# A change to a kernel

A Trainium2 kernel in raw Bass. Each change is traced through the code before it is run; then its result is given, and at the end why.

## The inputs

From the reference program:

~~~python
D_MODEL = 2048
BATCH = 1
SEQ = 1024
DEPTH = 1
MIX_WIDTH = D_MODEL
LRU_WIDTH = MIX_WIDTH // 2
LRU_BLOCKS = 8
LRU_BLOCK_DIM = LRU_WIDTH // LRU_BLOCKS
CONV_WIDTH = 4
LRU_C = 8.0
ATT_WIDTH = MIX_WIDTH - LRU_WIDTH
ATT_HEADS = 8
HEAD_DIM = ATT_WIDTH // ATT_HEADS
KV_LATENT = 256
IDX_HEADS = 16
IDX_DIM = 64
INDEX_TOPK = 256
Q_BLOCK = 128
REL_BUCKETS = 32
REL_MAX_DIST = 128
EPS = 1e-6
IN_SIZES = (
    LRU_WIDTH,
    LRU_WIDTH,
    ATT_HEADS * HEAD_DIM,
    KV_LATENT,
    ATT_WIDTH,
    IDX_HEADS * IDX_DIM,
    IDX_DIM,
    IDX_HEADS,
)
IN_COLS = sum(IN_SIZES)
IN_SPLITS = tuple(int(v) for v in np.cumsum(IN_SIZES)[:-1])
kernel_name = "hymba_rglru_dsa_hybrid"
_drawn_inputs = setup_inputs
def setup_inputs(seed: int = 0) -> dict:
    key = jax.random.key(seed)
    ks = jax.random.split(key, 20)
    f32 = jnp.float32
    nrm = lambda k, shape, scale: jax.random.normal(k, shape, f32) * scale
    a0 = jax.random.uniform(ks[9], (DEPTH, LRU_WIDTH), f32, 0.9, 0.999)
    s0 = a0 ** (1.0 / LRU_C)
    lam = jnp.log(s0) - jnp.log1p(-s0)
    return {
        "x": nrm(ks[0], (BATCH, SEQ, D_MODEL), 1.0),
        "norm_g": 1.0 + nrm(ks[1], (DEPTH, D_MODEL), 0.02),
        "w_in": nrm(ks[2], (DEPTH, D_MODEL, IN_COLS), D_MODEL ** -0.5),
        "conv_w": nrm(ks[3], (DEPTH, CONV_WIDTH, LRU_WIDTH), CONV_WIDTH ** -0.5),
        "conv_b": nrm(ks[4], (DEPTH, LRU_WIDTH), 0.01),
        "lru_wa": nrm(ks[5], (DEPTH, LRU_BLOCKS, LRU_BLOCK_DIM, LRU_BLOCK_DIM), LRU_BLOCK_DIM ** -0.5),
        "lru_ba": nrm(ks[6], (DEPTH, LRU_WIDTH), 0.01),
        "lru_wx": nrm(ks[7], (DEPTH, LRU_BLOCKS, LRU_BLOCK_DIM, LRU_BLOCK_DIM), LRU_BLOCK_DIM ** -0.5),
        "lru_bx": nrm(ks[8], (DEPTH, LRU_WIDTH), 0.01),
        "lru_lambda": lam,
        "ckv_norm_g": 1.0 + nrm(ks[10], (DEPTH, KV_LATENT), 0.02),
        "idx_k_norm_g": 1.0 + nrm(ks[11], (DEPTH, IDX_DIM), 0.02),
        "idx_k_norm_b": nrm(ks[12], (DEPTH, IDX_DIM), 0.01),
        "w_uk": nrm(ks[13], (DEPTH, ATT_HEADS, HEAD_DIM, KV_LATENT), HEAD_DIM ** -0.5),
        "w_uv": nrm(ks[14], (DEPTH, ATT_HEADS, KV_LATENT, HEAD_DIM), KV_LATENT ** -0.5),
        "w_out": nrm(ks[15], (DEPTH, MIX_WIDTH, D_MODEL), MIX_WIDTH ** -0.5),
        "rel_bias": nrm(ks[16], (REL_BUCKETS, ATT_HEADS), 0.5),
        "final_norm_g": 1.0 + nrm(ks[17], (D_MODEL,), 0.02),
    }
def setup_inputs(seed=0):
    import zlib
    import numpy as np
    out = dict(_drawn_inputs(seed))
    spreads = {}
    factors = {'norm_g': 4.841,
     'conv_b': 10.77,
     'lru_ba': 64.0,
     'lru_bx': 64.0,
     'ckv_norm_g': 8.0,
     'idx_k_norm_g': 8.0,
     'idx_k_norm_b': 8.0,
     'final_norm_g': 8.002}
    for name, (base, spread) in spreads.items():
        noise = np.random.default_rng([zlib.crc32(name.encode()), seed]).standard_normal(out[name].shape)
        drawn = base * np.exp(spread * noise) if base else spread * noise
        out[name] = __import__('jax').numpy.asarray(drawn.astype(out[name].dtype))
    for name, factor in factors.items():
        out[name] = (out[name] * factor).astype(out[name].dtype)
    return out
~~~

## The kernel

This version passes the check below. Parts that the changes do not touch are left out, as marked.

~~~python
import math
from contextlib import ExitStack
import concourse.bass as bass
from concourse import mybir
F32 = mybir.dt.float32
F32R = mybir.dt.float32r
BF16 = mybir.dt.bfloat16
ALU = mybir.AluOpType
ACT = mybir.ActivationFunctionType
AX = mybir.AxisListType
ds = bass.ds
P = 128
D = 2048
S = 1024
KT = D // P
QB = S // P
LRU = 1024
G = LRU // P
CONV = 4
NH = 8
# ... lines 21 to 35 left out
T_KW, T_C, T_QI, T_LRU, T_ATT = 0, 1, 3, 11, 27
TILES = 43
PARS = (CONV + 4) * G + CT + 2
XB = 4
WARM = 36
AHEAD = 3
FIRST_SCORED = TOPK // P
UNITS = 2 * (QB - FIRST_SCORED)
# ... lines 44 to 47 left out
FULL = sum((q + 1) * P for q in range(QB))
OFF = [P * q * (q + 1) // 2 for q in range(QB)]
# ... lines 50 to 80 left out
def layer(nc, a, out):
    x, w_in, w_out = a["x"][0], a["w_in"][0], a["w_out"][0]
    yh_d = nc.dram_tensor("y_hi_dram", [G, P, S], F32).ap()
    yl_d = nc.dram_tensor("y_lo_dram", [G, P, S], F32).ap()
    qh_d = nc.dram_tensor("q_hi_dram", [NH, P, S], F32).ap()
    ql_d = nc.dram_tensor("q_lo_dram", [NH, P, S], F32).ap()
    gate_d = nc.dram_tensor("gate_dram", [NH, P, S], F32).ap()
# ... lines 88 to 94 left out
    ctx = ExitStack()
    with ctx:
        def sem(name):
            return ctx.enter_context(nc.semaphore(name))
        def alloc(stack):
            return lambda name, shape, dt=F32: stack.enter_context(nc.sbuf_tensor(name, shape, dt))
        sb = alloc(ctx)
# ... lines 102 to 104 left out
        sums = sb("sums", [P, QB, 3])
# ... lines 106 to 111 left out
        pw = ExitStack()
        sW = alloc(pw)
        w_nat = sW("w_nat", [P, QB, IH])
        par_t = sW("par_t", [P, PARS + 4])
        conv_w = par_t[:, 0:CONV * G].rearrange("p (j g) -> p j g", g=G)
        lru_p = par_t[:, CONV * G:(CONV + 4) * G].rearrange("p (k g) -> p k g", g=G)
        c_g = par_t[:, PARS - 4:PARS - 2]
        k_gb = par_t[0:ID, PARS - 2:PARS]
        decay = sW("decay", [P, 2, G])
        sp_t = sW("sp_t", [P, 5, G])
        pw.close()
        wk_hi = sb("wk_hi", [P, CT, HD], F32R)
        ph = ExitStack()
        sbp = alloc(ph)
# ... lines 126 to 128 left out
        p0 = ExitStack()
        s0 = alloc(p0)
# ... lines 131 to 140 left out
        p0.close()
        scores = sbp("scores", [P, SCORED])
        pb = ExitStack()
        sB = alloc(pb)
        ki_hi = sB("ki_hi", [P, S], F32R)
        ki_lo = sB("ki_lo", [P, S], F32R)
        pa = ExitStack()
        sA = alloc(pa)
        kw_sb = sA("kw_sb", [KW, S])
        k_t = sA("k_t", [ID, S])
        c_sb = sA("c_sb", [P, CT, S])
        c_sq = sA("c_sq", [P, CT, S])
        c_rs = sA("c_rs", [P, S])
        ones_k = sA("ones_k", [ID, ID])
        ones_c = sA("ones_c", [P, P])
        pa.close()
        stack_a1 = sB("stack_a1", [P, S], F32R)
        stack_b1 = sB("stack_b1", [P, S], F32R)
        stack_a0 = sB("stack_a0", [P, S], F32R)
        stack_b0 = sB("stack_b0", [P, S], F32R)
        relu = [sB(f"relu{i}", [P, S]) for i in range(2)]
        stack_a, stack_b = [stack_a0, stack_a1], [stack_b0, stack_b1]
        pb.close()
        pc = ExitStack()
        sC = alloc(pc)
# ... lines 166 to 171 stand in the diff
        pu.close()
        pu = ExitStack()
        q_out_hi = alloc(pu)("q_out_hi", [P, S], F32R)
        pu.close()
        av = sC("av", [P, S])
        ig = sC("ig", [P, S])
        pu = ExitStack()
        sU = alloc(pu)
        wk0_hi = sU("wk0_hi", [P, NH * CT // 2, HD], F32R)
        wk0_lo = sU("wk0_lo", [P, NH * CT // 2, HD], F32R)
        pu.close()
        pu = ExitStack()
        wuv = alloc(pu)("wuv", [P, PAIRS, CT, 2, HD])
        pu.close()
        pu = ExitStack()
        wuv_lo = alloc(pu)("wuv_lo", [P, PAIRS, CT, 2, HD], F32R)
        pu.close()
        xc = sC("xc", [P, S])
        pu = ExitStack()
        xc_hi = alloc(pu)("xc_hi", [P, S], F32R)
        pu.close()
# ... lines 193 to 201 stand in the diff
        mask_at = 4 * (3 * PIECES * PK * P + SCORED + 6 * S + 2 * P)
        pu = ExitStack()
        wuk = alloc(pu)("wuk", [P, NH, C])
        pu.close()
        pu = ExitStack()
        sU = alloc(pu)
        wk1_hi = sU("wk1_hi", [P, NH * CT // 2, HD], F32R)
        wk1_lo = sU("wk1_lo", [P, NH * CT // 2, HD], F32R)
        pu.close()
        pu = ExitStack()
        wuv_hi = alloc(pu)("wuv_hi", [P, PAIRS, CT, 2, HD], F32R)
        pu.close()
        wuk_hi, wuk_lo = [wk0_hi, wk1_hi], [wk0_lo, wk1_lo]
        mask = sC("mask", [P, FULL], BF16)
        wg_hi = sC("wg_hi", [P, 2, P], F32R)
        wg_lo = sC("wg_lo", [P, 2, P], F32R)
        top8 = sC("top8", [P, QB, 8])
        pc.close()
        ph.close()
        ph = ExitStack()
        s3 = alloc(ph)
        pu = ExitStack()
        c_t = alloc(pu)("c_t", [P, CT, S])
        pu.close()
        vP1 = s3("vP1", [P, QB, 2, HD])
        k_hi = s3("k_hi", [P, S], F32R)
        k_lo = s3("k_lo", [P, S], F32R)
        vP0 = s3("vP0", [P, QB, 2, HD])
# ... lines 230 to 241 left out
        before = 4 * (2 * CT * S + 4 * S + 21 * P + 14 * 2 * P + 4 * P + 2 * P + 2 * P + 5 * CT * HD)
# ... lines 243 to 246 left out
        ph.close()
        ph = ExitStack()
        s4 = alloc(ph)
# ... lines 250 to 268 left out
        ph.close()
        latent = slice(G - CT, G)
        c_hi, c_lo = hT_hi[:, latent, :], hT_lo[:, latent, :]
        PS = [ctx.enter_context(nc.psum_tensor(f"ps{i}", [P, S], F32)) for i in range(4)]
        PJ, X = PS[0:2], PS[2:4]
        PROB_AT = [15 * P, 16 * P, 18 * P, 8 * P, 0, 15 * P, 8 * P, 0]
        prob = [prob_sb[:, PROB_AT[q]:PROB_AT[q] + (q + 1) * P] for q in range(QB)]
# ... lines 276 to 293 left out
        wuk_st = [sem("wuk_st0"), sem("wuk_st1")]
# ... lines 295 to 297 left out
        wuv_st = sem("wuv_st")
# ... lines 299 to 303 left out
        x_rest = [sem(f"x_rest{i}") for i in range(QB - XB)]
# ... lines 305 to 316 left out
        pj_free = [sem("pj_free0"), sem("pj_free1")]
# ... lines 318 to 352 left out
        y_hi_s = sem("y_hi_s")
        y_lo_s = sem("y_lo_s")
        y_hi_st = sem("y_hi_st")
        y_lo_st = sem("y_lo_st")
# ... lines 357 to 359 left out
        q_lo_st = sem("q_lo_st")
        gate_st = sem("gate_st")
# ... lines 362 to 404 left out
        def projected(par, rows):
            return PJ[par][rows, :].rearrange("p (n s) -> p n s", s=NT)[:, :, 0:IXN]
# ... lines 407 to 411 left out
        def w_rows(c0, n):
            v = w_in.rearrange("(j k p) e -> j p k e", j=PIECES, p=P)
            return [v[j, :, :, ds(c0, n)] for j in range(PIECES)]
        block = ctx.enter_context(nc.Block())
        @block.sync
        def _(sp):
# ... lines 418 to 441 left out
            for name, n, m in [("conv_w", CONV * G, P), ("conv_b", G, P), ("lru_ba", G, P), ("lru_bx", G, P),
                               ("lru_lambda", G, P), ("ckv_norm_g", CT, P), ("idx_k_norm_g", 1, ID),
# ... lines 444 to 459 left out
            with sp.Fori(0, 5) as i:
# ... lines 461 to 464 left out
            def gate_loads(g):
                sp.wait_ge(gates_mm, g + 1)
                sp.dma_start(w_gates[:, 0, :], a["lru_wa"][0, ds(g, 1)].rearrange("o i j -> (o i) j")
                             ).then_inc(gw_in, 16)
                sp.dma_start(w_gates[:, 1, :], a["lru_wx"][0, ds(g, 1)].rearrange("o i j -> (o i) j")
# ... lines 470 to 472 left out
            gate_loads(0)
            def y_stores(g):
                sp.wait_ge(y_hi_s, g + 1)
                sp.dma_start(yh_d[ds(g, 1)].rearrange("o p s -> (o p) s"), y_hi[:, :].bitcast(F32)).then_inc(y_hi_st, 16)
                sp.wait_ge(y_lo_s, g + 1)
                sp.dma_start(yl_d[ds(g, 1)].rearrange("o p s -> (o p) s"), y_lo[:, :].bitcast(F32)).then_inc(y_lo_st, 16)
            with sp.Fori(1, G) as g:
                lru_loads(g)
                gate_loads(g)
                y_stores(g - 1)
            def att_loads(h):
                weights(T_ATT + 2 * h, COL_Q + h * P)
                weights(T_ATT + 1 + 2 * h, COL_GB + h * P)
            def q_stores(h):
                sp.wait_ge(pj_free[1], h + T_ATT // 2 + 2)
                sp.dma_start(qh_d[ds(h, 1)].rearrange("o p s -> (o p) s"), q_out_hi[:, :].bitcast(F32)).then_inc(q_hi_st, 16)
# ... lines 489 to 495 stand in the diff
            att_loads(1)
            q_stores(0)
            gate_store(0)
            for k in range(2):
                sp.wait_ge(wuk_lo_s, k + 1)
                for dst, src in ((wkh_d, wuk_hi[k]), (wkl_d, wuk_lo[k])):
                    sp.dma_start(dst[k * NH // 2:(k + 1) * NH // 2].rearrange("h c t d -> c h t d"),
                                 src[:, :, :].bitcast(F32).rearrange("c (h t) d -> c h t d", t=CT)).then_inc(wuk_st[k], 16)
            sp.wait_ge(wuk_st[0], 32)
            for h in range(NH):
                sp.dma_start(wuv[:, h // 2, :, h % 2, :], a["w_uv"][0, h].rearrange("(t p) d -> p t d", p=P)
                             ).then_inc(wuv_in, 16)
            att_loads(2)
            q_stores(1)
            gate_store(1)
            sp.wait_ge(wuv_lo_s, 1)
# ... lines 512 to 528 stand in the diff
            def tb_load(h):
                src = bias_d[h:h + 1, P - 1:P - 1 + P * (BR - 1)].rearrange("o (p m) -> (o p) m", p=P)[:, 0:2 * P]
                sp.dma_start(tb[h % 2][:, :], src).then_inc(tb_ld[h % 2], 16)
            def y_loads(g, landed):
                for dst, src in ((hT_hi, yh_d), (hT_lo, yl_d)):
                    sp.dma_start(dst[:, g, :].bitcast(F32), src[g]).then_inc(landed, 16)
# ... lines 535 to 546 stand in the diff
            sp.wait_ge(bias_st, 16)
            tb_load(0)
            gate_store(NH - 1)
            sp.wait_ge(y_hi_st, 16 * (G + 1))
            sp.wait_ge(y_lo_st, 16 * (G + 1))
            sp.wait_ge(w_used, 4 * (TILES - 1) + G // PK + 4)
            def head_loads(h):
                sp.wait_ge(k_mm_s, 2 * h + 2)
                wk_loads(h + 1)
                sp.wait_ge(lg_mm, 8 * h + 4)
                q_loads(h + 1, 0)
                if h > 0:
                    sp.wait_ge(lg_used, 8 * h)
                tb_load(h + 1)
                if h == 0:
                    sp.wait_ge(v_mm_s, 4)
                    wv_loads(1)
                if h < G - CT:
                    y_loads(h, y_ld)
                if h in (1, 3):
                    sp.wait_ge(v_mm_s, 2 * h + 6)
                    wv_loads((h + 3) // 2)
# ... lines 569 to 573 left out
            def out_weights(cg, chunk, js=range(OP)):
                for j in js:
                    sp.wait_ge(wo_lo_s, 8 * cg + j + 1)
                    sp.dma_start(wo_raw[j % 4], v_out[j, :, :, ds(chunk * OC, OC)]
# ... lines 578 to 582 left out
            for g in range(G - CT, G):
# ... lines 584 to 605 left out
            with sp.Fori(1, OCH) as c:
# ... lines 607 to 623 left out
        def _(pool):
# ... lines 625 to 635 left out
            def scale_kw(j):
                pool.wait_ge(w_in_s[j], 16)
                part = w_raw[:, j, :, 0:KW]
                nc.gpsimd.tensor_tensor(part, part, gain(j, KW), ALU.mult).then_inc(kw_g_s, 1)
# ... lines 640 to 650 left out
                    scale_kw(j + 1)
                cut_kw(j)
            def low(t):
                for j in range(PIECES):
                    part = w_raw[:, j, :, :]
                    pool.wait_ge(w_in_s[j], 16 * t + 16)
                    nc.gpsimd.tensor_tensor(part, part, gain(j, P), ALU.mult).then_inc(w_g_s, 1)
                    pool.wait_ge(w_hi_s, 4 * t + j + 1)
                    nc.gpsimd.tensor_tensor(w_lo[:, j, :, :], part, w_hi[:, j, :, :].bitcast(F32), ALU.subtract
                                            ).then_inc(w_lo_s, 1)
            def low_y(g):
                pool.wait_ge(y_hi_s, g + 1)
                nc.gpsimd.tensor_tensor(y_lo[:, :], sg[:, :], y_hi[:, :].bitcast(F32), ALU.subtract).then_inc(y_lo_s, 1)
            with pool.Fori(1, T_LRU + 2) as t:
                low(t)
            with pool.Fori(1, G) as g:
                low(g * 2 + T_LRU)
# ... lines 668 to 675 stand in the diff
            pool.wait_ge(gate_st, 16 * (NH + 1))
            def low_out(c, js):
                for j in js:
                    pool.wait_ge(wo_hi_s, 8 * c + j + 1)
                    nc.gpsimd.tensor_tensor(wo_lo[j % 2][:, :, :], wo_raw[j % 4],
                                            wo_hi[j % 2][:, :, :].bitcast(F32), ALU.subtract).then_inc(wo_lo_s, 1)
            def gate_loads(h, last=False):
                for r in range(4):
                    pool.wait_ge(o_used, 4 * h + r + 3)
                    pool.dma_start(gate[:, r % 2, :], gate_d[ds(h, 1), :, 2 * r * P:2 * (r + 1) * P].rearrange(
                        "o p s -> (o p) s")).then_inc(gate_ld[r % 2], 16)
                    if last and r == 1:
                        low_out(0, [0])
            for h in range(NH):
                gate_loads(h, last=(h == NH - 1))
            pool.wait_ge(lg_mm, 8 * NH)
            low_out(0, [1])
            with pool.Fori(0, CHUNKS - 3) as c:
# ... lines 694 to 701 left out
        def _(act):
            nc.scalar.sem_inc(ix_relu, 2)
            nc.scalar.sem_inc(pj_free[0], 1)
            nc.scalar.sem_inc(pj_free[1], 1)
# ... lines 706 to 709 left out
            nc.scalar.sem_inc(y_lo_st, 16)
            nc.scalar.sem_inc(q_hi_st, 16)
            nc.scalar.sem_inc(q_lo_st, 16)
            nc.scalar.sem_inc(gate_st, 16)
# ... lines 714 to 741 left out
            for i in range(QB):
                high_x(i)
                if i + 2 < QB:
# ... lines 745 to 753 left out
            nc.scalar.activation(kw_sb[:, :], PJ[0][0:KW, :], ACT.Copy).then_inc(pj_free[0], 1)
            high(2)
            act.wait_ge(w_used, done(1))
            nc.scalar.activation(c_sb[:, 0, :], PJ[1][:, :], ACT.Copy).then_inc(pj_free[1], 1)
            act.wait_ge(pj_free[1], 2)
# ... lines 759 to 766 left out
            nc.scalar.activation(c_sb[:, 1, :], PJ[0][:, :], ACT.Copy).then_inc(pj_free[0], 1)
            act.wait_ge(pj_free[0], 3)
# ... lines 769 to 795 left out
            def act_b(t, par, first=False):
                stacks(t - 1, 1 - par)
                if first:
# ... lines 799 to 804 left out
            act_b(T_QI + 1, 0, first=True)
            act.wait_ge(c_st, 16 * CT)
            with act.Fori(0, 3) as i:
# ... lines 808 to 812 left out
            def high_y(g):
                act.wait_ge(y_lru, g + 2)
                nc.scalar.activation(y_hi[:, :], sg[:, :], ACT.Copy).then_inc(y_hi_s, 1)
            def lru(g, first=False):
                par = lambda k: lru_p[:, k, ds(g, 1)]
                if not first:
                    high(g * 2 + (T_LRU + 1), range(2))
                    high_y(g - 1)
                    high(g * 2 + (T_LRU + 1), range(2, PIECES))
                act.wait_ge(w_used, g * 8 + done(T_LRU))
                nc.scalar.activation(xc[:, :], PJ[1][:, :], ACT.Identity, scale=conv_w[:, CONV - 1, ds(g, 1)],
# ... lines 824 to 826 left out
                act.wait_ge(pj_free[1], g + T_LRU // 2 + 2)
                nc.scalar.activation(xc_hi[:, :], xc[:, :], ACT.Copy).then_inc(xc_hi_s, 1)
                high(g * 2 + (T_LRU + 2))
                act.wait_ge(gates_mm, g + 2)
                act.wait_ge(y_hi_st, 16 * g + 16)
                nc.scalar.activation(rg[:, :], X[0][:, :], ACT.Sigmoid, bias=par(1)).then_inc(r_sig, 1)
                nc.scalar.activation(ig[:, :], X[1][:, :], ACT.Sigmoid, bias=par(2)).then_inc(i_sig, 1)
                act.wait_ge(y_lo_st, 16 * g + 16)
                nc.scalar.activation(sg[:, :], PJ[0][:, :], ACT.Sigmoid).then_inc(g_sig, 1)
                act.wait_ge(r_sig, g + 1)
                nc.scalar.activation(th[:, :], rg[:, :], ACT.Tanh, scale=decay[:, 0, ds(g, 1)])
                s = step.did(nc.scalar.activation(av[:, :], rg[:, :], ACT.Exp, scale=decay[:, 1, ds(g, 1)]))
                act.wait_ge(act_step, s)
                nc.scalar.activation(rg[:, :], av[:, :], ACT.Square).then_inc(a_sq, 1)
                act.wait_ge(one_m, g + 1)
                nc.scalar.activation(th[:, :], th[:, :], ACT.Sqrt).then_inc(root, 1)
            lru(0, first=True)
            with act.Fori(1, G) as g:
# ... lines 845 to 853 stand in the diff
                if not last:
                    high(h * 2 + (T_ATT + 2))
                else:
                    act.wait_ge(c_ld, 16)
                    act.wait_ge(w_used, 4 * (TILES - 1) + G // PK + 4)
# ... lines 859 to 876 stand in the diff
                part = slice(k * NT, (k + 1) * NT)
                nc.scalar.activation(k_hi[:, part], X[1][:, part], ACT.Copy).then_inc(k_hi_s, 1)
            def copy_v(i, n, bank):
                act.wait_ge(v_mm_s, 4 * i + n + 1)
                nc.scalar.activation(vP[i % 2][:, 2 * n:2 * n + 2, :, :].rearrange("p t o d -> p (t o d)"), bank,
                                     ACT.Copy).then_inc(v_cp, 1)
            def softexp(h, q):
                act.wait_ge(lg_used, 8 * h + q + 1)
                nc.scalar.activation(prob[q], prob[q], ACT.Exp, scale=-1.0,
                                     bias=sums[:, q, 0:1], accum_out=sums[:, q, 1:2]).then_inc(p_exp, 1)
            def p_copy(h, q):
                act.wait_ge(p_tp, 8 * h + q + 4)
                if q % 2 == 0:
                    act.wait_ge(ro_mm, 4 * h + q // 2 + 3)
                nc.scalar.activation(pT[(q // 2) % 2][:, 0:q + 1, (q % 2) * P:(q % 2) * P + P],
                                     LG[q][:, 0:(q + 1) * P].rearrange("p (t s) -> p t s", s=P),
                                     ACT.Copy).then_inc(p_cp, 1)
            def out_high(cg, js):
                for j in js:
                    act.wait_ge(wo_in[j % 4], 32 * cg + 16 * (j // 4) + 16)
                    act.wait_ge(wo_used, 8 * cg + j + 1)
                    nc.scalar.activation(wo_hi[j % 2][:, :, :], wo_raw[j % 4], ACT.Copy
                                         ).then_inc(wo_hi_s, 1)
            def act_head(h):
                last = h == NH - 1
                for q in range(QB):
                    p_copy(h, q)
                    if q + 1 == QB and not last:
                        softexp(h + 1, 0)
# ... lines 906 to 915 stand in the diff
                    if q == 5:
                        if not last:
                            high_k(h + 1, 0)
                        softexp(h, 7)
                        if not last:
                            high_k(h + 1, 1)
                        else:
                            out_high(0, [1])
            high_k(0, 0)
            high_k(0, 1)
            act.wait_ge(c_lo_s, 1)
            for n in range(2):
                copy_v(0, n, X[0][:, n * NT:(n + 1) * NT])
            softexp(0, 0)
            softexp(0, 1)
# ... lines 931 to 936 stand in the diff
            def squares(cg, c, half=None):
                for q in range(HALF_T):
                    act.wait_ge(o_add, 4 * cg + q + 9)
                    act.wait_ge(o_sq, 4 * cg + q + 1)
                    nc.scalar.activation(junk4[:, :], res[q][:, ds(c * OC, OC)], ACT.Square,
                                         accum_out=ssq[:, q, ds(c, 1)]).then_inc(o_sq, 1)
                    if half == 1:
                        root_mean(q, 1)
                if half == 0:
                    root_mean(0, HALF_T)
            def root_mean(q, n):
                act.wait_ge(f_tot, 1 if n > 1 else q + 2)
                nc.scalar.activation(fstat[:, 1, q:q + n], fstat[:, 0, q:q + n], ACT.Sqrt, scale=1.0 / D,
                                     bias=eps[:, :]).then_inc(f_sd, 1)
            def last_high(ns):
                for n in ns:
# ... lines 953 to 956 left out
            with act.Fori(0, OCH - 1) as c:
# ... lines 958 to 963 left out
            with act.Fori(0, OCH - 3) as c:
# ... lines 965 to 974 left out
        def _(pe):
# ... lines 976 to 984 left out
            for n in range(WARM):
                nc.tensor.transpose(PJ[0][:, 0:P], ident[:, :], ident[:, :])
# ... lines 987 to 1003 left out
            def keys_tokens(at, n):
                for kt in range(KT):
                    if kt % PK == 0:
                        pe.wait_ge(w_lo_s, PIECES + kt // PK + 1)
                    o, tok = PJ[0][0:KW, at:at + n], slice(at, at + n)
# ... lines 1009 to 1012 left out
            def project_tile(t, par, turn, between=None, parts=ALL_TOKENS, js=range(PIECES), last_part=True):
                pe.wait_ge(pj_free[par], turn + 1)
                for j in js:
                    pe.wait_ge(w_lo_s, 4 * t + j + 1 + PIECES)
                    for k in range(PK):
                        kt = j * PK + k
                        for at, tok, n in parts:
                            last = triple(PJ[par][:, at:at + n], j, k, slice(tok, tok + n))
# ... lines 1021 to 1025 left out
            for i in range(QB):
                if i + 1 < QB:
# ... lines 1028 to 1031 left out
                elif i > 3:
                    project_tile(T_C, 1, 0, parts=ALL_TOKENS[:1], js=[i - 4], last_part=False)
            pe.wait_ge(h_lo, 2 * QB)
# ... lines 1035 to 1042 left out
            pe.wait_ge(pj_free[0], 2)
# ... lines 1044 to 1055 left out
            for q in range(QB):
# ... lines 1057 to 1067 left out
            def score(t, par, turn, ms, first=False):
                for m in ms:
# ... lines 1070 to 1072 left out
                    if m == 0:
                        pe.wait_ge(pj_free[par], turn + 2)
                    if m == 0 and first:
                        pe.wait_ge(ki_done, 2)
                        pe.wait_ge(w_nat_s, 1)
                    if m == 1 and first:
# ... lines 1079 to 1088 left out
            def step_b(t, par, turn, first=False, parts=IX_TOKENS):
                before = turn - 1 + par
                project_tile(t, par, turn, between=lambda kt: score(
                    t - 1, 1 - par, before, range(kt - 3, kt - 2) if 3 <= kt < UNITS + 3 else [], first), parts=parts)
            step_b(T_QI + 1, 0, 2, first=True)
            with pe.Fori(0, 3) as i:
# ... lines 1095 to 1097 left out
            def lru(g, first=False):
                if not first:
# ... lines 1100 to 1110 left out
            lru(0, first=True)
            with pe.Fori(1, G) as g:
                lru(g)
            project_tile(T_ATT, 1, T_ATT // 2)
            project_tile(T_ATT + 1, 0, (T_ATT + 1) // 2)
            pe.wait_ge(wuk_in, 16)
            pe.wait_ge(i_sig, G + 1)
# ... lines 1118 to 1122 left out
            with pe.Fori(1, NH) as h:
                project_tile(h * 2 + T_ATT, 1, h + T_ATT // 2)
                project_tile(h * 2 + (T_ATT + 1), 0, h + (T_ATT + 1) // 2)
            def keys(o, k):
                for t in range(CT):
                    hi, lo = (hT[:, G - CT + t, k * NT:(k + 1) * NT] for hT in (hT_hi, hT_lo))
# ... lines 1129 to 1137 left out
            def values(i, n, bank):
                pe.wait_ge(wv_ld, 32 * i + 32)
                for s in range(2):
                    tok = slice((2 * n + s) * P, (2 * n + s + 1) * P)
                    o = bank[:, s * 2 * HD:(s + 1) * 2 * HD]
                    for t in range(CT):
                        hi, lo = (hT[:, G - CT + t, tok] for hT in (hT_hi, hT_lo))
# ... lines 1145 to 1168 left out
            def read_out(h, pr):
# ... lines 1170 to 1174 left out
                elif pr >= 2 and h < NH - 1:
# ... lines 1176 to 1195 left out
            def out_early(j, q):
                pe.wait_ge(y_ld, 32 * (G - CT))
                pe.wait_ge(wo_lo_s, j + 5)
                out_rows(0, 0, j, q)
            def pe_head(h):
                last = h == NH - 1
                for q in range(QB):
# ... lines 1203 to 1206 left out
                    if 0 < q < QB - AHEAD:
                        logits(h, q + AHEAD)
                    elif q > 5 and not last:
# ... lines 1210 to 1231 left out
            pe.wait_ge(pj_free[0], TILES // 2 + 2)
            pe.wait_ge(pj_free[1], TILES // 2 + 1)
# ... lines 1234 to 1241 left out
            def out_chunk(cg, th, u, step=1, first=False):
                for j in range(OP):
                    if first and j == HALF_T - 1:
                        pe.wait_ge(y_ld_end, 32 * CT)
                    if first and j == HALF_T:
                        pe.wait_ge(y_att, 4 * NH + 1)
                    pe.wait_ge(wo_lo_s, 8 * cg + step * j + 5)
                    for q in range(HALF_T):
                        if j == 0:
                            pe.wait_ge(o_add, 4 * cg + q + 1)
                        if first and (j, q) in EARLY:
                            continue
# ... lines 1254 to 1257 left out
            out_chunk(0, 0, 0, first=True)
# ... lines 1259 to 1277 left out
        def _(dve):
# ... lines 1279 to 1284 left out
            tt, stt = nc.vector.tensor_tensor, nc.vector.scalar_tensor_tensor
# ... lines 1286 to 1293 left out
            def norm_x(i):
# ... lines 1295 to 1297 left out
                nc.vector.tensor_scalar(xin[:, i % XB, :], xin[:, i % XB, :], inverse, None, ALU.mult
                                        ).then_inc(x_norm, 1)
            def low_x(i):
                for j in range(2):
                    dve.wait_ge(h_hi, 2 * i + j + 1)
                    part = (slice(None), slice(8 * j, 8 * j + 8), slice(i * P, (i + 1) * P))
                    tt(hT_lo[part], X[j][:, :].rearrange("p (t s) -> p t s", s=P),
                       hT_hi[part].bitcast(F32), ALU.subtract).then_inc(h_lo, 1)
            norm_x(0)
            for i in range(QB):
                if i + 1 < QB:
# ... lines 1309 to 1313 left out
            dve.wait_ge(x_tp, 2 * QB)
# ... lines 1315 to 1319 left out
            for q in range(FIRST_SCORED, QB):
# ... lines 1321 to 1324 left out
            chain(nc.vector.tensor_scalar(sp_t[:, 4, :], lam, -1.0, None, ALU.mult))
            chain(nc.vector.tensor_scalar(sp_t[:, 2, :], sp_t[:, 4, :], 0.0, None, ALU.max))
            tt(sp_t[:, 0, :], sp_t[:, 4, :], lam, ALU.min).then_inc(sp_in, 1)
            dve.wait_ge(k_mean, 1)
            tt(kw_sb[0:ID, :], kw_sb[0:ID, :], X[0][0:ID, :], ALU.subtract).then_inc(k_dev, 1)
# ... lines 1330 to 1333 left out
            chain(tt(s_, s_, z, ALU.mult))
            chain(tt(q_, s_, s_, ALU.mult))
            chain(nc.vector.tensor_scalar(p_, q_, 1.0 / 13, None, ALU.mult))
            for n in (11, 9, 7, 5, 3):
                chain(stt(p_, p_, 1.0 / n, q_, ALU.add, ALU.mult))
            chain(stt(p_, p_, 1.0, s_, ALU.add, ALU.mult))
            chain(stt(p_, p_, 2.0, sp_t[:, 2, :], ALU.mult, ALU.add))
            chain(nc.vector.tensor_scalar(decay[:, 0, :], p_, 8.0, None, ALU.mult))
            nc.vector.tensor_scalar(decay[:, 1, :], p_, -8.0, None, ALU.mult).then_inc(dec_s, 1)
            dve.wait_ge(k_sd, 1)
            chain(nc.vector.reciprocal(k_t[:, :], k_t[:, :]))
            tt(kw_sb[0:ID, :], kw_sb[0:ID, :], k_t[:, :], ALU.mult).then_inc(k_nrm, 1)
            dve.wait_ge(w_tp, 1)
            nc.vector.tensor_scalar(w_nat[:, :, :], X[0][:, 0:QB * IH].rearrange("p (q h) -> p q h", h=IH),
                                    IH ** -0.5 * ID ** -0.5, None, ALU.mult).then_inc(w_nat_s, 1)
            dve.wait_ge(k_ln, 3)
            tt(ki_lo[0:ID, :], k_t[:, :], ki_hi[0:ID, :].bitcast(F32), ALU.subtract).then_inc(ki_done, 1)
            tt(ki_lo[ID:P, :], k_t[:, :], ki_hi[0:ID, :].bitcast(F32), ALU.subtract).then_inc(ki_done, 1)
            def stacks(t, par):
                dve.wait_ge(st_hi, t * 2 - 2 * (T_QI - 1))
                a, b = slice(0, ID), slice(ID, P)
                tt(scored(stack_a[par], b), projected(par, a), scored(stack_a[par], a).bitcast(F32), ALU.subtract)
                tt(scored(stack_b[par], a), projected(par, b), scored(stack_b[par], b).bitcast(F32), ALU.subtract
                   ).then_inc(pj_free[par], 1)
            def norm_latent(j):
# ... lines 1359 to 1362 left out
                for t in range(CT):
                    stt(c_sb[:, t, tok], c_sb[:, t, tok], c_g[:, t:t + 1], c_rs[:, tok], ALU.mult, ALU.mult
                        ).then_inc(c_done, 1)
            def add_scores(t, first=False):
                for m in range(UNITS):
                    if first and m % 2 == 1 and m < 8:
# ... lines 1369 to 1376 left out
                    stt(acc, relu[m % 2][:, 0:w], w_nat[:, q, ds(head, 1)], acc, ALU.mult, ALU.add
                        ).then_inc(ix_acc, 1)
            def dve_b(t, par, first=False):
                stacks(t - 1, 1 - par)
                add_scores(t - 1, first)
            dve_b(T_QI + 1, 0, first=True)
            with dve.Fori(0, 3) as i:
# ... lines 1384 to 1388 left out
            def top_rounds(n):
                for _ in range(n):
                    for q in range(FIRST_SCORED, QB):
# ... lines 1392 to 1394 left out
                    for q in range(FIRST_SCORED, QB):
# ... lines 1396 to 1399 left out
            per = ROUNDS // (G + NH)
            with dve.Fori(0, G) as g:
                step.enter(g, 2 + 12 * per + 4)
                dve.wait_ge(xc0, g + 1)
                xa = PJ[1]
                for n in (1, 2, 3):
                    tap = stt(xc[:, n:], xa[:, 0:S - n], conv_w[:, CONV - 1 - n, ds(g, 1)], xc[:, n:],
                              ALU.mult, ALU.add)
                    if n < 3:
                        chain(tap)
                    else:
                        tap.then_inc(pj_free[1], 1)
                dve.wait_ge(wg_hi_s, g + 1)
                tt(wg_lo[:, :, :], w_gates[:, :, :], wg_hi[:, :, :].bitcast(F32), ALU.subtract)
                dve.wait_ge(xc_hi_s, g + 1)
                tt(xc_lo[:, :], xc[:, :], xc_hi[:, :].bitcast(F32), ALU.subtract).then_inc(gates_lo_s, 1)
                top_rounds(per)
                dve.wait_ge(a_sq, g + 1)
                stt(th[:, :], rg[:, :], 1.0, th[:, :], ALU.add, ALU.mult).then_inc(one_m, 1)
                dve.wait_ge(i_sig, g + 2)
                chain(tt(ig[:, :], ig[:, :], xc[:, :], ALU.mult))
                dve.wait_ge(g_sig, g + 1)
                tt(sg[:, :], PJ[0][:, :], sg[:, :], ALU.mult).then_inc(pj_free[0], 1)
                dve.wait_ge(root, g + 1)
                chain(nc.vector.memset(th[:, 0:1], 1.0))
                chain(tt(ig[:, :], ig[:, :], th[:, :], ALU.mult))
                chain(nc.vector.tensor_tensor_scan(rg[:, :], av[:, :], ig[:, :], 0.0, ALU.mult, ALU.add))
                tt(sg[:, :], sg[:, :], rg[:, :], ALU.mult).then_inc(y_lru, 1)
                step.leave(G)
# ... lines 1429 to 1443 stand in the diff
                finish_gate(h)
                if h == 0:
                    for k in range(2):
                        dve.wait_ge(wuk_hi_s, k + 1)
                        tt(wuk_lo[k][:, :, :], X[k][:, :].rearrange("p (t d) -> p t d", d=HD),
                           wuk_hi[k][:, :, :].bitcast(F32), ALU.subtract).then_inc(wuk_lo_s, 1)
                else:
                    dve.wait_ge(wuv_hi_s, 1)
                    tt(wuv_lo[:, :, :, :, :], wuv[:, :, :, :, :], wuv_hi[:, :, :, :, :].bitcast(F32), ALU.subtract
                       ).then_inc(wuv_lo_s, 1)
            with dve.Fori(2, NH - 1) as h:
                step.enter(h - 2, 12 * per)
                low_q(h)
                top_rounds(per)
                finish_gate(h)
                step.leave(NH - 3)
            low_q(NH - 1)
            top_rounds(per)
            dve.wait_ge(wuv_st, 32)
            for q in range(FIRST_SCORED, QB):
                nc.vector.tensor_scalar(mask[:, OFF[q]:OFF[q] + (q + 1) * P], scores[:, off(q):off(q) + (q + 1) * P],
                                        (NEG + TAKEN) / 2, BIG, ALU.is_gt, ALU.mult)
            nc.vector.memset(mask[:, P:2 * P], 0.0)
            nc.vector.tensor_scalar(mask[:, 0:P], causal[:, :], NEG / 2, BIG, ALU.is_lt, ALU.mult)
            nc.vector.tensor_scalar(mask[:, 2 * P:3 * P], causal[:, :], NEG / 2, BIG, ALU.is_lt, ALU.mult
# ... lines 1469 to 1471 left out
            def low_k(h, k):
                dve.wait_ge(k_hi_s, 2 * h + k + 1)
                part = slice(k * NT, (k + 1) * NT)
                tt(k_lo[:, part], X[1][:, part], k_hi[:, part].bitcast(F32), ALU.subtract).then_inc(k_lo_s, 1)
            def softmin(h, q):
                w = (q + 1) * P
                n = min(w, 2 * P)
                p = h % 2
                if q == 0:
                    dve.wait_ge(tb_ld[p], 16 * (h // 2) + 16)
                dve.wait_ge(lg_mm, 8 * h + q + 1)
                lg = LG[q]
                chain(tt(lg[:, w - n:w], lg[:, w - n:w], tb[p][:, 2 * P - n:2 * P], ALU.add))
                dve.wait_ge(p_tp, 8 * h + q + 1)
                hold()
                nc.vector.tensor_tensor_reduce(prob[q], lg[:, 0:w], mask[:, OFF[q]:OFF[q] + w],
                                               1.0, 3.0e38, ALU.add, ALU.min, sums[:, q, 0:1]
                                               ).then_inc(lg_used, 1)
            def normalise(h, q):
                dve.wait_ge(p_exp, 8 * h + q + 1)
                chain(nc.vector.reciprocal(sums[:, q, 2:3], sums[:, q, 1:2]))
                nc.vector.tensor_scalar(prob[q], prob[q], sums[:, q, 2:3], None, ALU.mult).then_inc(p_norm, 1)
            def gated(h, r):
                dve.wait_ge(ro_mm, 4 * h + r + 5)
                dve.wait_ge(gate_ld[r % 2], h * 32 + 16 * (r // 2) + 16)
                dve.wait_ge(y_att, 4 * h + r + 1)
                tt(yf[:, :], X[1][:, (r % 2) * NT:(r % 2) * NT + 2 * P], gate[:, r % 2, :], ALU.mult).then_inc(o_used, 1)
            def cut_y(h, r):
                tok = slice(2 * r * P, 2 * (r + 1) * P)
                dve.wait_ge(o_used, 4 * h + r + 5)
                y3 = yf[:, :].rearrange("p (o s) -> p o s", o=1)
                chain(nc.vector.tensor_copy(hT_hi[:, ds(h + G, 1), tok], y3))
                tt(hT_lo[:, ds(h + G, 1), tok], y3, hT_hi[:, ds(h + G, 1), tok].bitcast(F32), ALU.subtract
# ... lines 1505 to 1537 stand in the diff
            low_k(0, 1)
            softmin(0, 0)
            softmin(0, 1)
            softmin(0, 2)
            normalise(0, 0)
            normalise(0, 1)
            for h in range(NH):
                dve_head(h)
            dve.wait_ge(y_att, 4 * NH + 1)
            def add_residual(cg, c, u, half=None):
                for q in range(HALF_T):
                    if q < HALF_T - 1 or half == 1:
                        dve.wait_ge(o_mm, cg * (HALF_T - 1) + q + 1)
                    else:
                        dve.wait_ge(wo_used, cg * OP + OP + 2)
                    r = res[q][:, ds(c * OC, OC)]
                    tt(r, PS[2 * u + q // 2][:, (q % 2) * NT:(q % 2) * NT + OC], r, ALU.add).then_inc(o_add, 1)
# ... lines 1555 to 1558 left out
            def final_norm(cg, q, n):
# ... lines 1560 to 1563 left out
                for k in range(q, q + n):
                    for part, g in ((slice(0, D // 2), gf0), (slice(D // 2, D), gf1)):
                        stt(res[k][:, part], res[k][:, part], fstat[:, 2, k:k + 1], g[:, :],
                            ALU.mult, ALU.mult).then_inc(f_out, 1)
            dve.wait_ge(gf_in, 32)
            for half in range(2):
                dve.wait_ge(res_in, 64 * (half + 1))
                with dve.Fori(0, OCH // 2 - 1) as i:
# ... lines 1572 to 1602 left out
~~~

## The check

Each version is built for the chip and then run in the instruction-level simulator with its race detector on. The run must end, and the outputs must be finite and agree with the reference within bounds. A version can fail by a data race, a semaphore race, a deadlock, NaN or inf, wrong values, a read of memory that it has not written, or a refusal by the build. The simulator fills memory that was never written with NaN and refuses most reads of bytes that still belong to an earlier tile. The race detector takes semaphore waits and drains, with what follows from them, as order. Queue order serves between TensorE's matmuls and transposes, except in the row-tile case below; on another engine it does not order a compute instruction's write after an earlier compute instruction's read, whatever the distance. It also counts as data races, when nothing orders them, two engines on one PSUM bank and 32-partition quadrant, reads included; two matmuls from different row tiles of one tiling mode into one bank and quadrant; and two Pool instructions in which different Q7 cores both read or both write the same 16 partitions, the cores being counted from each operand's start partition. A wait on an engine's compute instruction covers its earlier compute instructions. Most reads of SBUF or PSUM bytes last written under another tensor's name are refused, padding included.

## Change 1, to the kernel above

~~~diff
--- before.py
+++ after.py
@@ -166,6 +166,9 @@
         pu = ExitStack()
         y_hi = alloc(pu)("y_hi", [P, S], F32R)
         pu.close()
+        pu = ExitStack()
+        q_out_lo = alloc(pu)("q_out_lo", [P, S], F32R)
+        pu.close()
         rg = sC("rg", [P, S])
         pu = ExitStack()
         xc_lo = alloc(pu)("xc_lo", [P, S], F32R)
@@ -193,9 +196,6 @@
         th = sC("th", [P, S])
         pu = ExitStack()
         y_lo = alloc(pu)("y_lo", [P, S], F32R)
-        pu.close()
-        pu = ExitStack()
-        q_out_lo = alloc(pu)("q_out_lo", [P, S], F32R)
         pu.close()
         sg = sC("sg", [P, S])
         w_gates = sC("w_gates", [P, 2, P])
@@ -489,7 +489,7 @@
                 sp.dma_start(ql_d[ds(h, 1)].rearrange("o p s -> (o p) s"), q_out_lo[:, :].bitcast(F32)).then_inc(q_lo_st, 16)
             def gate_store(h):
                 sp.wait_ge(pj_free[0], h + (T_ATT + 1) // 2 + 2)
-                sp.dma_start(gate_d[ds(h, 1)].rearrange("o p s -> (o p) s"), rg[:, :]).then_inc(gate_st, 16)
+                sp.dma_start(gate_d[ds(h, 1)].rearrange("o p s -> (o p) s"), ig[:, :]).then_inc(gate_st, 16)
             att_loads(0)
             sp.dma_start(wuk[:, :, :], a["w_uk"][0].rearrange("h d c -> d h c")).then_inc(wuk_in, 16)
             y_stores(G - 1)
@@ -512,17 +512,23 @@
             for dst, src in ((wvh_d, wuv_hi), (wvl_d, wuv_lo)):
                 sp.dma_start(dst.rearrange("i p t o d -> p i (t o d)"),
                              src[:, :, :, :, :].bitcast(F32).rearrange("p i t o d -> p i (t o d)")).then_inc(wuv_st, 16)
-            with sp.Fori(3, NH) as h:
-                att_loads(h)
-                q_stores(h - 1)
-                gate_store(h - 1)
-            q_stores(NH - 1)
             def wk_loads(h):
                 for dst, src in ((wk_hi, wkh_d), (wk_lo, wkl_d)):
                     sp.dma_start(dst[:, :, :].bitcast(F32), src[h]).then_inc(wk_ld, 16)
             def wv_loads(i):
                 for dst, src in ((wv_hi, wvh_d), (wv_lo, wvl_d)):
                     sp.dma_start(dst[:, :, :, :].bitcast(F32), src[i]).then_inc(wv_ld, 16)
+            for k in range(2):
+                sp.wait_ge(wuk_st[k], 32)
+            sp.wait_ge(y_lo_st, 16 * (G + 1))
+            wk_loads(0)
+            sp.wait_ge(wuv_st, 32)
+            wv_loads(0)
+            with sp.Fori(3, NH) as h:
+                att_loads(h)
+                q_stores(h - 1)
+                gate_store(h - 1)
+            q_stores(NH - 1)
             def q_loads(h, k):
                 for dst, src in ((q_hi, qh_d), (q_lo, ql_d)):
                     sp.dma_start(dst[:, k * NT:(k + 1) * NT].bitcast(F32), src[h, :, k * NT:(k + 1) * NT]).then_inc(q_ld[k], 16)
@@ -535,12 +541,7 @@
             sp.wait_ge(c_st, 16 * CT)
             sp.wait_ge(w_lo_s, 4 * TILES + 4)
             sp.dma_start(c_t[:, :, :], c_d.rearrange("t p s -> p t s")).then_inc(c_ld, 16)
-            for k in range(2):
-                sp.wait_ge(wuk_st[k], 32)
             sp.wait_ge(q_lo_st, 16 * (NH + 1))
-            wk_loads(0)
-            sp.wait_ge(wuv_st, 32)
-            wv_loads(0)
             sp.wait_ge(q_hi_st, 16 * (NH + 1))
             for k in range(2):
                 q_loads(0, k)
@@ -668,8 +669,9 @@
                 low(g * 2 + (T_LRU + 1))
                 low_y(g - 1)
             low(T_ATT)
+            low(T_ATT + 1)
             low_y(G - 1)
-            with pool.Fori(T_ATT + 1, TILES) as t:
+            with pool.Fori(T_ATT + 2, TILES) as t:
                 low(t)
             pool.wait_ge(c_hi_s, 1)
             nc.gpsimd.tensor_tensor(c_lo, c_t[:, :, :], c_hi.bitcast(F32), ALU.subtract).then_inc(c_lo_s, 1)
@@ -845,9 +847,10 @@
                 step.enter(g - 1, 1)
                 lru(g)
                 step.leave(G - 1)
-            high_y(G - 1)
-            def att(h, last):
+            def att(h, last=False, first=False):
                 high(h * 2 + (T_ATT + 1))
+                if first:
+                    high_y(G - 1)
                 act.wait_ge(w_used, h * 8 + done(T_ATT))
                 act.wait_ge(q_hi_st, h * 16 + 16)
                 nc.scalar.activation(q_out_hi[:, :], PJ[1][:, :], ACT.Copy, scale=-HD ** -0.5).then_inc(q_hi_s, 1)
@@ -859,18 +862,19 @@
                     nc.scalar.activation(c_hi, c_t[:, :, :], ACT.Copy).then_inc(c_hi_s, 1)
                 act.wait_ge(w_used, h * 8 + done(T_ATT + 1))
                 act.wait_ge(pj_free[0], h + (T_ATT + 1) // 2 + 1)
+                act.wait_ge(gate_st, h * 16 + 16)
                 nc.scalar.activation(ig[:, :], PJ[0][:, :], ACT.Sigmoid).then_inc(d_sig, 1)
-            att(0, False)
+            att(0, first=True)
             for k in range(2):
                 act.wait_ge(wuk_tp, 2)
                 nc.scalar.activation(wuk_hi[k][:, :, :], X[k][:, :].rearrange("p (t d) -> p t d", d=HD), ACT.Copy
                                      ).then_inc(wuk_hi_s, 1)
-            att(1, False)
+            att(1)
             act.wait_ge(wuv_in, 16 * NH)
             act.wait_ge(wuk_st[1], 32)
             nc.scalar.activation(wuv_hi[:, :, :, :, :], wuv[:, :, :, :, :], ACT.Copy).then_inc(wuv_hi_s, 1)
             with act.Fori(2, NH - 1) as h:
-                att(h, False)
+                att(h)
             att(NH - 1, True)
             def high_k(h, k):
                 act.wait_ge(k_mm_s, 2 * h + k + 1)
@@ -906,10 +910,10 @@
                         softexp(h + 1, 1)
                     elif q + 2 < QB and q not in (2, 5):
                         softexp(h, q + 2)
+                    if q == 1:
+                        softexp(h, 4)
                     if q < 2 and h < NH - 2:
                         copy_v(h // 2 + 1, 2 * (h % 2) + q, X[1][:, q * NT:(q + 1) * NT])
-                    if q == 1:
-                        softexp(h, 4)
                     if last and q == 3:
                         act.wait_ge(ro_mm, 4 * (NH - 2) + 4)
                         out_high(0, [0])
@@ -931,6 +935,7 @@
             for n in range(2):
                 copy_v(0, 2 + n, X[1][:, n * NT:(n + 1) * NT])
             act.wait_ge(q_hi_st, 16 * (NH + 1))
+            act.wait_ge(q_lo_st, 16 * (NH + 1))
             act.wait_ge(gate_st, 16 * (NH + 1))
             for h in range(NH):
                 act_head(h)
@@ -1429,15 +1434,13 @@
             dve.wait_ge(y_lru, G + 1)
             def finish_gate(h):
                 dve.wait_ge(d_sig, h + 1)
-                dve.wait_ge(gate_st, h * 16 + 16)
-                tt(rg[:, :], PJ[0][:, :], ig[:, :], ALU.mult).then_inc(pj_free[0], 1)
+                tt(ig[:, :], PJ[0][:, :], ig[:, :], ALU.mult).then_inc(pj_free[0], 1)
             def low_q(h):
                 dve.wait_ge(q_hi_s, h + 1)
                 dve.wait_ge(q_lo_st, h * 16 + 16)
                 stt(q_out_lo[:, :], PJ[1][:, :], -HD ** -0.5, q_out_hi[:, :].bitcast(F32), ALU.mult, ALU.subtract
                     ).then_inc(pj_free[1], 1)
             dve.wait_ge(y_hi_st, 16 * (G + 1))
-            dve.wait_ge(y_lo_st, 16 * (G + 1))
             for h in range(2):
                 low_q(h)
                 top_rounds(per)
@@ -1505,33 +1508,30 @@
                    ).then_inc(y_att, 1)
             def dve_head(h):
                 last = h == NH - 1
-                for q in range(QB):
-                    sooner = last and q < QB - AHEAD - 1
-                    if sooner:
-                        softmin(h, q + AHEAD)
-                    if q < QB - AHEAD:
-                        normalise(h, q + 2)
-                    if q in (4, 5, 7):
-                        gated(h, {4: 0, 5: 1, 7: 2}[q])
-                    if sooner:
-                        continue
-                    if q < QB - AHEAD:
-                        softmin(h, q + AHEAD)
-                    elif q == 6 and not last:
-                        softmin(h + 1, 0)
-                        softmin(h + 1, 1)
-                    elif q == 7 and not last:
-                        softmin(h + 1, 2)
-                    if q == 5:
-                        normalise(h, 7)
-                        if not last:
-                            low_k(h + 1, 1)
-                    elif q > 5 and not last:
-                        normalise(h + 1, q - 6)
-                    if q in (4, 5, 7):
-                        cut_y(h, {4: 0, 5: 1, 7: 2}[q])
-                    if q == 4 and not last:
-                        low_k(h + 1, 0)
+                for q in range(3):
+                    softmin(h, q + AHEAD)
+                    normalise(h, q + 2)
+                softmin(h, 6)
+                gated(h, 0)
+                cut_y(h, 0)
+                normalise(h, 5)
+                normalise(h, 6)
+                gated(h, 1)
+                softmin(h, 7)
+                if not last:
+                    low_k(h + 1, 0)
+                cut_y(h, 1)
+                normalise(h, 7)
+                if not last:
+                    low_k(h + 1, 1)
+                    softmin(h + 1, 0)
+                    softmin(h + 1, 1)
+                    normalise(h + 1, 0)
+                gated(h, 2)
+                if not last:
+                    softmin(h + 1, 2)
+                    normalise(h + 1, 1)
+                cut_y(h, 2)
                 gated(h, 3)
                 cut_y(h, 3)
             low_k(0, 0)
~~~

### Trace

1. The hunks, in diff order.
 - `q_out_lo` [P,S] F32R moves from the slot reused by `sg` to the slot reused by `rg`.
 - `gate_store` reads `ig` instead of `rg`.
 - SP: `wk_loads(0)` and `wv_loads(0)` move before the `Fori(3, NH)` loop, with a new wait `y_lo_st >= 16*(G+1)`.
 - SP: the old places of those loads are deleted.
 - Pool: `low(T_ATT + 1)` now precedes `low_y(G - 1)`; the loop starts at `T_ATT + 2`.
 - ACT: `high_y(G - 1)` moves into `att(0)` after `high(T_ATT + 1)`.
 - ACT: a `gate_st` wait is added before the `ig` write; call arguments change.
 - ACT: `softexp(h, 4)` moves ahead of `copy_v`; a final `q_lo_st` wait is added.
 - DVE: `finish_gate` works in place in `ig` and loses its `gate_st` wait; `dve.wait_ge(y_lo_st, 16 * (G + 1))` is removed.
 - DVE: `dve_head` is rewritten as a straight sequence.

2. Slots. Each temporary stack is closed before the next allocation, so the next one starts at the same offset. `y_hi`, `q_out_lo` and `rg` are each 1024 words, 4096 bytes per partition, and now share one slot exactly. `xc_lo`, `q_out_hi` and `av` share the next one, then comes `ig`. `y_lo` and `sg` still share theirs. Nothing grows, so there is no space question.

3. Names. Is anything read under a stale name? `q_out_lo` is written by `stt(q_out_lo[:, :], ...)` and read by `q_stores` under that name. `ig` is written by the Sigmoid, rewritten by `finish_gate`, and read by `gate_store` as `ig`. No stale read arises from these lines.

4. `ig` reuse. ACT writes `ig` for head h after `gate_st >= 16h+16`. With the initial 16, h=0 passes at once, h=1 needs store 0, and h=7 needs store 6. The store itself waits `pj_free[0]`, incremented by `finish_gate`. Before h=0, DVE last read `ig` in the scan of lru(7); `high_y(G-1)` waits `y_lru >= G+1` in ACT ahead of that write. Closed by the `y_lru` and `gate_st` waits. Dropping `gate_st` on DVE is harmless, since DVE waits `d_sig`, which follows ACT's own wait.

5. `q_out_lo` over `rg`. DVE's read of `rg` in `tt(sg, sg, rg)` carries `y_lru`, and `dve.wait_ge(y_lru, G + 1)` is kept. ACT's accesses of `rg` come before `y_lru` too. The `rg` users are closed.

6. `q_out_lo` over `y_hi`. The last `y_hi` is written by `high_y(7)`, giving `y_hi_s` = 8. It has two readers. SP stores it with `y_hi_st`. Pool's `low_y(7)` reads it: `tensor_tensor(y_lo[:, :], sg[:, :], y_hi[:, :].bitcast(F32), ...)`, incrementing `y_lo_s`. DVE overwrites the slot in `low_q(0)`. The remaining waits are `y_hi_st >= 144`, `q_hi_s >= 1` and `q_lo_st >= 16`, the last met by the initial increment. The wait `y_hi_st >= 144` covers the SP store. Does anything cover the Pool read?

7. First route, `y_hi_st`. `y_stores(7)` issues the y_hi DMA straight after `y_hi_s >= 8`; the wait on `y_lo_s` comes after that issue. So `y_hi_st` reaches 144 without any regard to `low_y(7)`. The removed `y_lo_st` wait was what tied DVE to it, through `y_lo_s`, the y_lo DMA and `y_lo_st`.

8. Second route, `q_hi_s >= 1`. ACT's sequence in `att(0)` is `high(T_ATT+1)`, `high_y(7)`, wait `w_used` at `done(T_ATT)`, wait `q_hi_st >= 16`, then the `q_out_hi` copy. The `w_used` count comes from PE's tile 27, whose `project_tile` waits `w_lo_s >= 4*27+j+5`, that is 113 to 116. Pool's order is now low(27), low(28), low_y(7). A wait on low(27) covers only earlier Pool work. The body of `high` is left out, but at most it depends on low(28)'s `w_g_s` for its own tile, which also precedes low_y(7). The next Pool-dependent ACT call, `high(29)`, stands after the `q_hi_s` increment. No order reaches low_y(7).

9. Does another trip have such an order, so that the count above is misread? In the loop, ACT's `rg` write of lru(g) comes after `high(g*2 + T_LRU+2)`. If `high` waits for Pool's scaling, that tile's Pool work stands after `low_y(g-1)`, because Pool runs low, low, low_y in each trip. Such cover belongs to a tile later than low_y. At `att(0)` the corresponding tile is 29, and `high(29)` is too late for `q_hi_s`. The difference is real.

10. Timing. After `y_hi_s` = 8 the two readers start together. By the Trainium skill's GPSIMD page, a two-input fp32 add costs about 2.6 cycles per element, so 1024 elements take over 2 µs. The DMA page puts a DMA's fixed cost near 2 µs. The overwrite can land while Pool still reads. Even where it does not, the detector counts only waits and drains, with what follows from them, as order for this pair.

11. Weight loads on SP. `wk_hi` reuses the region of `w_nat`, `par_t`, `decay` and `sp_t`. The added `y_lo_st >= 144` follows lru(7), so the ACT and DVE reads of `decay` and `conv_w` are over. The places of `wk_lo`, `wv_hi` and `wv_lo` are in left-out lines, so those are not judged. The DRAM copies are complete by `wuk_st[k] >= 32` and `wuv_st >= 32`, so the RAW side closes.

12. Possible deadlock around the reordered Pool. `att_loads(0)` issues tiles 27 and 28 before `y_stores(7)`, ACT runs high(28) before `high_y(7)`, and Pool runs low(28) before waiting `y_hi_s >= 8`. The orders agree, and no cycle shows in the printed lines.

13. `dve_head`. All eight softmins and eight normalises remain per head: 3 to 7, then 0 to 2 of the next, and norms 2 to 7, then 0 and 1. `gated` still runs 0 to 3, each `yf` rewrite waiting `y_att` from the preceding `cut_y`. With `gated(h,1)` before `softmin(h,7)`, DVE waits `ro_mm >= 4h+6`. Whether PE's readout of pair 1 needs softmin 7 first depends on left-out parts of `pe_head`, so this is left open; it runs later than step 6 in any case.

14. Weighing. Most waits that went away are replaced: `ig` by `gate_st` on ACT, the weight loads by `y_lo_st` on SP. The one on DVE also protected Pool's read of `y_hi`, which now lies under `q_out_lo`. That pair, Pool `low_y(7)` read against DVE `low_q(0)` write, lacks order on every schedule and comes before the head phase. The forecast is a data race in SBUF.

Verdict before the run: it fails with a data race (chance of passing: 7 in 100).

### Result

The version failed with a data race.

~~~text
RaceCondition: Single-core race (core 0)
WRITE(q_out_lo) without proper synchronization with prior op READ(y_hi) which is Pool instruction #253, but this WRITE is only synchronized with Pool instructions through #251.
Prior Instruction I-993 :  PL TensorTensor wait:S[y_hi_s]>=8 out=[dt.float32r@y_lo_set:[[1024, 128], [1, 1024]]] in=[dt.float32@sg_set:[[1024, 128], [1, 1024]], dt.float32@y_hi_set:[[1024, 128], [1, 1024]]] op=AluOpType.subtract  update:S[y_lo_s]++1
Current Instruction I-8572 : DVE TensorScalarPtr wait:S[q_lo_st]>=16 out=[dt.float32r@q_out_lo_set:[[1024, 128], [1, 1024]]] in=[dt.float32@ps1_set:[[1024, 128], [1, 1024]], -0.08838834764831845, dt.float32@q_out_hi_set:[[1024, 128], [1, 1024]]] op0=AluOpType.mult reverse0=False op1=AluOpType.subtract reverse1=False apply_transpose=False is_tensor_scalar_addr=False is_scalar_tensor_tensor=True is_tensor_tensor_scan=False negate_second_output=False  update:S[pj_free1]++1
~~~

## Trying a fix

Steps 6 to 8 found this fault: Pool #253 is `low_y(7)`, waiting `y_hi_s` >= 8 and reading `y_hi`; the unsynchronized writer is `low_q(0)`. Pool is covered only through #251. DVE must wait for all G counts of `y_lo_s`, which that very read increments.

~~~diff
--- before.py
+++ after.py
@@ -1442,4 +1442,5 @@
                     ).then_inc(pj_free[1], 1)
             dve.wait_ge(y_hi_st, 16 * (G + 1))
+            dve.wait_ge(y_lo_s, G)
             for h in range(2):
                 low_q(h)
~~~

`y_lo_s` rises once per `low_y`, so 8 means `low_y(7)` has finished; the store remains covered by `y_hi_st`. The new wait needs tile 28's weights and high parts, both prepared without `low_q(0)`, so no cycle appears. No allocation changes. The remaining risk is a hidden fault in the rewritten head order or the early weight loads, where lines are left out. A pass is likelier than not. Chance of passing: 77 in 100.

The patched version passed the check.

The pass confirms that this one wait closes the reported fault; no second fault appears, though the patched version was not run on a chip. It cures the fault with no more order than needed: `low_q(0)` can no longer overlap `low_y(7)`, and the store of `y_lo` may still be running. Restoring the deleted wait on `y_lo_st` would also serve, with that store added.

## Why change 1 failed

The rule is the check's: only semaphore waits and drains, with what follows from them, order a DVE write after a Pool read. Before the change, `rg` took those bytes and `q_out_lo` lay over `y_lo` and `sg`; the deleted wait reached `low_y` through the store of its result. The change also put `low(T_ATT + 1)` ahead of `low_y(G - 1)` on Pool. Counting back from #253, #251 is the last scaling of tile 28, which fits a wait in `high(T_ATT + 1)`, whose body is left out. In the old Pool order that scaling came after `low_y(7)`, so such a wait would have covered the read through `q_hi_s` even without the deleted wait. The Trainium skill's architecture page calls unsynchronised access to one memory a real hazard, so a chip could store wrong `y_lo` values; how often was not measured.

The trace in hindsight. Steps 6 to 8 decided it. Step 9 explains why ACT's write of `rg` over the same bytes inside the lru loop is covered, provided that `high`, which is left out, waits for Pool's scaling.

Recounted: 16·9 = 144, 4·27+5 = 113, and up to 116 for the fourth piece.

Step 10 is wrong that the two readers start together: Pool may still be in the last subtraction of `low(28)`, #252, when `y_hi_s` reaches 8. It also counts only the fixed cost of the DMA: by the fit on the page it used, taken for DMAs issued from GpSimd, the bytes of the 512 KiB store add about 1.2 µs. Its figures leave an overlap possible but do not show one.

Steps 8, 9, 11 and 13 leaned on left-out lines; the message's bound on Pool order fits step 8's bound on `high`. The patched version passes with the other edits in place, so the doubts in steps 11 to 13 about weight loads, Pool order and `dve_head` close for the simulator.

To carry over. When a buffer moves onto bytes that another name held, list every reader and writer of the old name on every engine and find an order that covers each. The completion of one reader, here the store of `y_hi`, does not cover a reader on another engine that it did not wait for. Do this before deleting a wait that seems to serve only the old placement, and again when work on one engine is reordered, since a wait covers only what stands before its increment.
